# A change to a kernel

A Trainium2 kernel in raw Bass. Each change is traced through the code before it is run; then its result is given, and at the end why.

## The inputs

From the reference program:

~~~python
D_MODEL = 1024
BATCH = 1
SEQ = 2048
DEPTH = 1
D_MIX = D_MODEL
D_ATTN = D_MIX // 2
D_POOL = D_MIX - D_ATTN
HEAD_DIM = 64
N_Q_HEADS = D_ATTN // HEAD_DIM
N_KV_HEADS = 2
Q_PER_KV = N_Q_HEADS // N_KV_HEADS
D_KV = N_KV_HEADS * HEAD_DIM
WINDOW = 128
BLOCK = 128
N_BUCKETS = 32
MAX_DISTANCE = 128
POOL_WINDOWS = (2, 4, 8, 16)
N_POOL_GROUPS = len(POOL_WINDOWS)
POOL_GROUP = D_POOL // N_POOL_GROUPS
D_IN = 2 * D_ATTN + 2 * D_KV + 2 * D_POOL
EPS = 1e-6
NEG = -1e30
D_A = D_MODEL
D_B = D_MODEL
D_MIX_2 = D_A + D_B
N_GROUPS_A = 8
N_HEADS_B = 8
HEAD_DIM_B = D_B // N_HEADS_B
CHUNK = 128
SHORT_CONV = 3
FILTER_EMB = 33
FILTER_HIDDEN = 64
DECAY_TARGET = 1e-2
FAST_DECAY_PCT = 0.3
SLOW_DECAY_PCT = 1.5
D_IN_2 = 4 * D_A + 3 * D_B
_drawn_inputs = setup_inputs
def setup_inputs(seed=0):
    out = dict(first_inputs(seed))
    for name, value in second_inputs(seed + 1).items():
        if name != "x":
            out[name + "_2"] = value
    return out
def setup_inputs(seed=0):
    import zlib
    import numpy as np
    out = dict(_drawn_inputs(seed))
    spreads = {}
    factors = {'attn_sink': 8.0,
     'conv_b_2': 200.0,
     'filt_w1_2': 179.26,
     'filt_b1_2': 200.0,
     'filt_freq1_2': 200.0,
     'filt_w2_2': 168.854,
     'filt_b2_2': 200.0,
     'filt_freq2_2': 200.0,
     'filt_w3_2': 164.152,
     'filt_b3_2': 200.0,
     'filt_freq3_2': 200.0,
     'filt_w_out_2': 157.571,
     'sgu_norm_w_2': 11.095,
     'sgu_norm_b_2': 27.904,
     'sgu_b_2': 5.165,
     'conv_w_2': 2.972,
     'hyena_skip_2': 3.103}
    for name, (base, spread) in spreads.items():
        noise = np.random.default_rng([zlib.crc32(name.encode()), seed]).standard_normal(out[name].shape)
        drawn = base * np.exp(spread * noise) if base else spread * noise
        out[name] = __import__('jax').numpy.asarray(drawn.astype(out[name].dtype))
    for name, factor in factors.items():
        out[name] = (out[name] * factor).astype(out[name].dtype)
    return out
~~~

## The kernel

This version passes the check below. Parts that the changes do not touch are left out, as marked.

~~~python
import math
from contextlib import ExitStack
import concourse.bass as bass
import numpy as np
from concourse import mybir
F32 = mybir.dt.float32
F32R = mybir.dt.float32r
ALU = mybir.AluOpType
ACT = mybir.ActivationFunctionType
AX_X = mybir.AxisListType.X
P = 128
D = 1024
S = 2048
KD = D // P
# ... lines 15 to 45 left out
def filter_row(eng, dst, src, rows, r, loaded):
    k, n = (0, 0) if r == 0 else ((r + 2) // 3, (r + 2) % 3)
    for half in range(2):
        row = bass.AP(src.tensor, (n * rows + k) * S + 1024 * half, [[0, HID], [1, 1024]])
        eng.dma_start(dst[HID * half:HID * half + HID], row).then_inc(loaded, 16)
# ... lines 51 to 104 left out
def first_block(nc, ctx, A, M, WOH, WOL, FH, FL, PS, kept, x1_d, h1_d, h2_d, wv_d):
# ... lines 106 to 253 left out
    def first_sync(sp, ahead_of_last, behind_mix, behind_stores):
        xt = A["x"].rearrange("o (i p) d -> p (o i) d", p=P)
        def tokens(c):
            chunk = slice(X_CHUNKS[c], X_CHUNKS[c + 1])
# ... lines 258 to 275 left out
        for half in range(2):
            p = slice(HID * half, HID * half + HID)
            sp.dma_start(W1[p, 0], A["filt_w1_2"]).then_inc(const_in, 16)
            sp.dma_start(VEC[p], A["filt_vec"]).then_inc(const_in, 16)
        for j, (kind, g, e0) in enumerate(tiles1):
            if j == 0:
                continue
            if 5 <= j < 9:
                h = slice((j - 5) * REL_HEADS, (j - 4) * REL_HEADS)
# ... lines 285 to 340 left out
        for half in range(2):
            p = slice(HID * half, HID * half + HID)
# ... lines 343 to 366 left out
    def first_scalar(s, ahead_of_scale, ahead_of_square, behind_square):
# ... lines 368 to 429 left out
        def features_high(i):
            s.wait_ge(attn_done, 2 * i + 2)
            s.wait_ge(pt_in[i % 2], 16 * (i // 2 + 1))
            if i >= 2:
                s.wait_ge(mix_done, i - 1)
            s.activation(FH[:, i % 2, 0:4], GA[:, :, P * i:P * i + P], ACT.Copy).then_inc(fh_done, 1)
            s.activation(FH[:, i % 2, 4:8], FL[:, i % 2, 4:8].bitcast(F32), ACT.Copy).then_inc(fh_done, 1)
# ... lines 437 to 444 left out
        for st, (n, g) in enumerate(STEPS):
# ... lines 446 to 457 left out
            if st == len(STEPS) - 2:
                s.wait_ge(wo_in, 16 * KD)
                s.wait_ge(scores_done, len(STEPS))
                features_high(0)
                weights_high(0)
        weights_high(1)
        features_high(1)
        for k in range(2, KD):
            weights_high(k)
        for i in range(NT):
# ... lines 468 to 474 left out
            if i + 2 < NT:
                features_high(i + 2)
# ... lines 477 to 495 left out
    def first_vector(v, ahead_of_last):
# ... lines 497 to 613 left out
        def features_low(i):
            v.wait_ge(fh_done, 2 * i + 2)
            v.tensor_tensor(FL[:, i % 2, 0:4], GA[:, :, P * i:P * i + P], FH[:, i % 2, 0:4].bitcast(F32), ALU.subtract)
            v.tensor_tensor(FL[:, i % 2, 4:8], FL[:, i % 2, 4:8].bitcast(F32), FH[:, i % 2, 4:8].bitcast(F32),
                            ALU.subtract).then_inc(fl_done, 1)
        gate(len(STEPS) - 2)
        features_low(0)
# ... lines 621 to 623 left out
        features_low(1)
# ... lines 625 to 630 left out
        for i in range(NT):
# ... lines 632 to 645 left out
            if i + 2 < NT:
                features_low(i + 2)
# ... lines 648 to 834 left out
CH = 256
NCH = D // CH
CC_WORDS = 2 * CH + 32
class Kept:
    def __init__(self, ctx, nc):
# ... lines 840 to 846 left out
        self.ya_stored = [sem("ya_stored%d" % i) for i in range(2)]
        self.y_in = [sem("y_in%d" % i) for i in range(2)]
# ... lines 849 to 852 left out
        self.yh_done = sem("yh_done")
        self.yl_done = sem("yl_done")
EARLY_OPS = 39
def first_layer(v, link, x, vec, bufs, first, last):
# ... lines 857 to 875 left out
    def pair_sum(s_, e, n, part, t, tmp):
        stt(s_, n, -part, t, MUL, ADD)
# ... lines 878 to 880 left out
        stt(tmp, n, -part, tmp, MUL, SUB)
# ... lines 882 to 984 left out
def second_inputs(nc, A, PS, first, first_ctx, CC, HP, kept, h1_d, h2_d, vn_d, bi_d, u_d, gx_d, yb_d, wv_d):
    with ExitStack() as outer:
# ... lines 987 to 1011 left out
        WR = region(6144, 2, 1024)
# ... lines 1013 to 1033 left out
        def row_load(eng, r):
            if r >= 4:
                eng.wait_ge(row_used, r - 3)
            filter_row(eng, ROWS[r % 4], h1_d, HID, r, row_in[r % 4])
# ... lines 1038 to 1063 left out
        def weight_load(eng, w):
            e0 = tiles[weights[w]][2]
            eng.dma_start(WR[:, w % 2].rearrange("p (k e) -> p k e", e=P), wv2[:, :, e0:e0 + P]).then_inc(wr_in[w % 2], 16)
        with ExitStack() as ctx:
# ... lines 1068 to 1087 left out
            def values_sync(sp):
# ... lines 1089 to 1106 left out
                def filter_constants():
                    for half in range(2):
                        p = slice(HID * half, HID * half + HID)
# ... lines 1110 to 1172 left out
            def values_scalar(s_, ahead_of_last):
# ... lines 1174 to 1183 left out
                def features_high(i):
                    s_.wait_ge(hh_in[i % 4], 16 * (i // 4 + 1))
                    if i == 4:
                        s_.wait_ge(first.h1_done, 1)
                    elif i == 8:
                        s_.wait_ge(first.h1_stored, 32)
                        s_.wait_ge(first.hs_transposed, NT)
                    elif i == 12:
                        s_.wait_ge(first.ht_stored, 16 * NT)
                    s_.activation(HX[:, high_at(i)], raw(i), ACT.Copy).then_inc(high_done, 1)
                def ahead_of_scale():
                    values_high(0)
                    features_high(0)
                    features_high(1)
                def ahead_of_square():
                    values_high(1)
                def behind_square():
                    values_high(2)
                    features_high(2)
                    values_high(3)
                    features_high(3)
                first.scalar(s_, ahead_of_scale, ahead_of_square, behind_square)
                features_high(4)
                for s in range(STEPS):
                    if s + 5 < NT:
                        features_high(s + 5)
# ... lines 1210 to 1220 left out
            def values_vector(v, ahead_of_last):
# ... lines 1222 to 1231 left out
                def features_low(i):
                    v.wait_ge(high_done, i + 1)
                    v.tensor_tensor(HX[:, low_at(i)], raw(i), HX[:, high_at(i)].bitcast(F32), ALU.subtract).then_inc(low_done, 1)
                def first_split():
                    values_low(0)
                    features_low(0)
                    features_low(1)
                    values_low(1)
                    values_low(2)
                    features_low(2)
                    values_low(3)
                    features_low(3)
                first.vector(v, first_split)
                for s in range(STEPS):
# ... lines 1246 to 1270 left out
                    if s + 4 < NT:
                        features_low(s + 4)
# ... lines 1273 to 1348 left out
        with ExitStack() as ctx:
# ... lines 1350 to 1383 left out
            def low_ready(eng, w):
                if w < 2:
                    eng.wait_ge(wl_done, NV + w + 1)
                else:
                    eng.wait_ge(low_added, 16 * (w - 1))
# ... lines 1389 to 1392 left out
            def _(sp):
# ... lines 1394 to 1407 left out
                for j, (kind, n, _) in enumerate(tiles):
                    if kind == "u":
                        sp.wait_ge(sgu_done, n + 1)
                        sp.dma_start(yb_d[n], AB[n % 2]).then_inc(yb_stored[n % 2], 16)
# ... lines 1412 to 1449 left out
            def _(s):
# ... lines 1451 to 1460 left out
                for j, (kind, n, _) in enumerate(tiles):
# ... lines 1462 to 1483 left out
                    elif (kind, n) == LAST_TILE:
                        w = CW[:, 8 * CONV.index(kind) + n]
                        s.wait_ge(gx_stored, 16 * (n + 1))
                        for half in range(2):
                            s.wait_ge(last_half_done, half + 1)
                            part = slice(1024 * half, 1024 * half + 1024)
                            s.activation(AB[0][:, part], ps[:, part], ACT.Identity, bias=w[:, 3:4], scale=w[:, 1:2]).then_inc(last_evac, 1)
# ... lines 1491 to 1592 left out
            def _(t):
# ... lines 1594 to 1604 left out
                for j, (kind, n, _) in enumerate(tiles):
# ... lines 1606 to 1615 left out
                    elif kind == "third":
                        t.wait_ge(h2_done, 1)
                        for side in range(2):
                            for c in range(NTC):
                                p = slice(HID * (c // 2), HID * (c // 2) + HID)
# ... lines 1621 to 1646 left out
def reduce_angle(link, v, x, out, tmp):
    link(v.tensor_scalar(tmp, x, float(np.float32(0.5 / math.pi)), MAGIC, ALU.mult, ALU.add))
    link(v.tensor_scalar(tmp, tmp, MAGIC, None, ALU.subtract))
    for i, part in enumerate(TWO_PI):
        dst = out if i == len(TWO_PI) - 1 else x
        link(v.scalar_tensor_tensor(out=dst, in0=tmp, scalar=-part, in1=x, op0=ALU.mult, op1=ALU.add))
# ... lines 1653 to 1657 left out
def long_convolution(nc, A, CC, HP, KX, M, PS, kept, L, gx_d, u_d, ya_d, yb_d):
    with ExitStack() as ctx:
# ... lines 1660 to 1687 left out
        LAST = 2 * NCH - 1
        GX_LAST = region_of(HP, 0, 2, S // 2)
        YR, WR, GP = late_regions(KX)
# ... lines 1691 to 1706 left out
        def lag_of(cc):
            return 2 if cc == NCH - 1 else 1
# ... lines 1709 to 1746 left out
        gx_last_in = sem("gx_last_in")
        gx_used = sem("gx_used")
        skipped = sem("skipped")
        ya_done = sem("ya_done")
        ya_stored = kept.ya_stored
        block = ctx.enter_context(nc.Block())
        @block.sync
        def _(sp):
            def chunk_constants(cc):
                c0 = CH * cc
                if cc >= 2:
                    sp.wait_ge(k_weighted, 16 * (cc - 1))
                for d in range(2):
                    sp.dma_start(WOC[cc % 2][HID * d:HID * d + HID],
                                 A["filt_w_out_2"][:, D * d + c0:D * d + c0 + CH]).then_inc(chunk_in[cc % 2], 16)
            def channels_in(ug):
                if ug:
                    sp.wait_ge(utr_done, 4 * ug)
                sp.dma_start(UIN, u_d[ug]).then_inc(uin_in, 16)
            def gate_in(ug):
                if ug == LAST:
                    sp.wait_ge(utr_done, 4 * LAST + 4)
                elif ug:
                    sp.wait_ge(ya_stored[(ug - 1) % 2], 16 * ((ug + 1) // 2))
                sp.dma_start(gated(ug), u_d[ug]).then_inc(gu_last_in if ug == LAST else gu_in, 16)
            def gate_half(n):
                ug, half = n // 2, n % 2
                if ug == LAST:
                    sp.wait_ge(kgen_done, 16 * NCH)
                elif n >= 2:
                    sp.wait_ge(gx_used, n - 1)
                sp.dma_start(gate_part(n), gx_d[ug][:, 1024 * half:1024 * half + 1024]).then_inc(gx_last_in if ug == LAST else gx_in[half], 16)
            def gated_out(ug):
                sp.wait_ge(ya_done, ug + 1)
                sp.dma_start(ya_d[ug], gated(ug)).then_inc(ya_stored[ug % 2], 16)
            sp.wait_ge(kept.u_stored, 128)
            channels_in(0)
            for dst, name in ((AF, "c_fwd"), (AFU.rearrange("p a b -> p (a b)"), "c_fwd_u"), (AI, "c_inv"),
                              (SKIP, "hyena_skip_2"), (IDENT, "c_ident")):
                sp.dma_start(dst, A[name]).then_inc(const2_in, 16)
            sp.dma_start(M[:, 0:8192], A["c_fft"]).then_inc(fc_in, 16)
            chunk_constants(1)
            channels_in(1)
            sp.wait_ge(kept.gx_stored, 128)
            for cc in range(NCH):
                gate_in(2 * cc)
                gate_half(4 * cc)
                gate_half(4 * cc + 1)
                if cc + 1 < NCH:
                    if cc + 2 < NCH:
                        chunk_constants(cc + 2)
                    channels_in(2 * cc + 2)
                    channels_in(2 * cc + 3)
                    gate_half(4 * cc + 2)
                    gated_out(2 * cc)
                    gate_in(2 * cc + 1)
                    gate_half(4 * cc + 3)
                    gated_out(2 * cc + 1)
            gate_in(LAST)
            gate_half(2 * LAST)
            gate_half(2 * LAST + 1)
# ... lines 1808 to 1822 stand in the diff
                sp.wait_ge(kept.wl_done, n - W_SLOTS + 1)
                late_weights(sp, A, WR, n, kept.wo_in)
            sp.wait_ge(ya_stored[0], 16 * NCH)
        @block.gpsimd
        def _(g):
            def absolute_added(kq):
                if kq < 16 or kq % 16 == 0:
                    return
                g.wait_ge(kabs_done, kq + 1)
                if sums_before(kq):
                    g.wait_ge(kabs_summed, 16 * sums_before(kq))
                g.dma_start(KSUM, KABS[kq % 2], accum_op=ALU.add).then_inc(kabs_summed, 16)
            for kq in range(16, 16 * NCH):
                g.wait_ge(k_weighted, kq - 3)
                g.dma_start(DEC[kq % 4], A["c_decay"][kq - 16]).then_inc(decay_in[kq % 4], 16)
                absolute_added(kq - 4)
            for kq in range(16 * NCH - 4, 16 * NCH):
                absolute_added(kq)
        @block.scalar
        def _(s):
            def decays(kq):
                if kq == 0:
                    s.wait_ge(kept.first_in, 64)
                if kq >= 4:
                    s.wait_ge(k_weighted, kq - 3)
                for x in range(2):
                    s.activation(DEC[kq % 4][:, CH * x:CH * x + CH], DELTA, ACT.Exp,
                                 scale=TNEG[:, 2 * kq + x:2 * kq + x + 1]).then_inc(decay_done, 1)
            def absolute(kq):
                cc, j = kq // 16, kq % 16
                s.wait_ge(k_weighted, kq + 1)
                out = KB[cc % 2][:, 512 * j:512 * j + 512]
                if j == 0:
                    if cc:
                        s.wait_ge(l1_done, cc)
                    s.activation(KSUM, out, ACT.Abs).then_inc(kabs_done, 1)
                else:
                    if cc == 0 and j > 2:
                        s.wait_ge(kabs_added, j - 2)
                    elif cc and j <= 2:
                        s.wait_ge(kabs_added, 15)
                        if cc > 1:
                            s.wait_ge(kabs_summed, 16 * 15 * (cc - 1))
                    elif cc:
                        s.wait_ge(kabs_summed, 16 * (sums_before(kq) - 1))
                    s.activation(KABS[j % 2], out, ACT.Abs).then_inc(kabs_done, 1)
            def inputs_out(ug):
                for q in range(4):
                    n = 4 * ug + q
                    s.wait_ge(utr_done, n + 1)
                    if q == 0 and ug:
                        s.wait_ge(au_done, 8 * ug)
                    s.activation(UIP[:, 2 * q:2 * q + 2], PS[:, q % 2, :].rearrange("p (a y c) -> p a y c", a=2, y=2),
                                 ACT.Copy).then_inc(ui_done, 1)
            def skip(ug):
                if ug == LAST:
                    s.wait_ge(gu_last_in, 16)
                else:
                    s.wait_ge(gu_in, 16 * (ug + 1))
                s.activation(gated(ug), gated(ug), ACT.Copy, scale=SKIP[:, ug:ug + 1]).then_inc(skipped, 1)
            def inverse_out(n):
                s.wait_ge(inv_done, n + 1)
                s.activation(UTB[:, n % 16], PS[:, 6, :].rearrange("p (y c) -> p y c", y=2), ACT.Copy).then_inc(z_done, 1)
            decays(0)
            for kq in range(16):
                if kq < 15:
                    decays(kq + 1)
                absolute(kq)
            s.wait_ge(const2_in, 16 * 5)
            inputs_out(0)
            inputs_out(1)
            for cc in range(NCH):
                for p in range(16):
                    n = 16 * cc + p
                    bank, ks = banks_of(n)[0], KS[:, p % 3]
                    s.wait_ge(kf_done, n + 1)
                    if n >= 3:
                        s.wait_ge(pm_done, n - 2)
                    for to in range(2):
                        s.activation(ks[HID * to:HID * to + HID, 0], PS[0:HID, bank, :], ACT.Copy).then_inc(ks_done, 1)
                    for to in range(2):
                        s.activation(ks[HID * to:HID * to + HID, 1], PS[HID:P, bank, :], ACT.Copy,
                                     scale=1.0 - 2.0 * to).then_inc(ks_done, 1)
                    if p == 0:
                        s.wait_ge(ks_done, ks_count(n) - 1)
                        s.activation(ks[0:1, 1, 0:CH], PS[HID:HID + 1, bank, 0:CH], ACT.Copy, scale=-1.0).then_inc(ks_done, 1)
                    if p >= lag_of(cc):
                        inverse_out(n - lag_of(cc))
                    if p:
                        if cc + 1 < NCH:
# ... lines 1913 to 1919 stand in the diff
                    weights_high(s, kept, L, 0)
                    weights_high(s, kept, L, 1)
                    inverse_out(16 * cc + 15)
                    s.wait_ge(pm_done, 64)
                    weights_high(s, kept, L, 2)
                    skip(2 * cc)
                    weights_high(s, kept, L, 3)
                    skip(2 * cc + 1)
                    for n in range(4, W_EARLY):
                        weights_high(s, kept, L, n)
                    continue
                absolute(16 * cc + 31)
                for n in range(16 * cc + 16 - lag_of(cc), 16 * cc + 16):
                    inverse_out(n)
                skip(2 * cc)
                inputs_out(2 * cc + 2)
                inputs_out(2 * cc + 3)
                skip(2 * cc + 1)
        @block.vector
        def _(v):
            v.memset(ONES, 1.0).then_inc(ones_set, 1)
            def weighted(kq):
                cc, j = kq // 16, kq % 16
                v.wait_ge(kgen_done, kq + 1)
                if cc:
                    v.wait_ge(decay_in[kq % 4], 16 * ((kq - 16) // 4 + 1))
                else:
                    v.wait_ge(decay_done, 2 * kq + 2)
                if j == 0 and cc >= 2:
                    v.wait_ge(ia_done, 8 * (cc - 1))
                out = KB[cc % 2][:, 512 * j:512 * j + 512]
                v.tensor_tensor(out.rearrange("p (c x) -> p x c", x=2), PS[:, sample_bank(kq), :].rearrange("p (x c) -> p x c", x=2),
                                DEC[kq % 4].rearrange("p (x c) -> p x c", x=2), ALU.mult).then_inc(k_weighted, 1)
            def summed(kq):
                j = kq
                if j:
                    v.wait_ge(kabs_done, kq + 1)
                    if j > 1:
                        v.wait_ge(kabs_added, j - 1)
                    v.tensor_tensor(KSUM, KSUM, KABS[j % 2], ALU.add).then_inc(kabs_added, 1)
            def filter_turned(cc, groups):
                for g in groups:
                    n = 16 * cc + g
                    if g == 0:
                        v.wait_ge(kabs_done, 16 * cc + 16)
                    v.wait_ge(ak_done, n + 1)
                    v.transpose(KTC[cc % 2][:, 16 * g:16 * g + 16], PS[:, n % 4, :]).then_inc(kt_done, 1)
            def inputs_turned(ug):
                ct = ug % 2
                for g in range(4):
                    n = 4 * ug + g
                    v.wait_ge(au_done, 2 * n + 2)
                    if g == 0 and ct == 0 and ug:
                        v.wait_ge(it_done, 2 * ug)
                    v.transpose(UTC[:, P * ct + 32 * g:P * ct + 32 * g + 32],
                                PS[:, 2 * (g % 2):2 * (g % 2) + 2, :].rearrange("p x (c i) -> p c x i", i=16)).then_inc(ut_done, 1)
            def outputs_turned(ug, halves=(0, 1)):
                cc, ct = ug // 2, ug % 2
                v.wait_ge(z_done, 16 * cc + 16)
                for h in halves:
                    c = P * ct + 64 * h
                    v.transpose(KTC[cc % 2][:, c:c + 64], UTC[:, c:c + 64]).then_inc(it_done, 1)
            def norm(cc):
                v.wait_ge(l1_done, cc + 1)
                for ct in range(2):
                    v.tensor_scalar(RL[:, cc % 2, ct:ct + 1], PS[:, 6 + ct, 0:1], 1e-6, None, ALU.add).then_inc(l1_read, 1)
                v.wait_ge(l1_read, 2 * cc + 2)
                v.reciprocal(RL[:, cc % 2], RL[:, cc % 2]).then_inc(rl_done, 1)
            def gate(ug):
                cc = ug // 2
                v.wait_ge(rl_done, cc + 1)
                v.wait_ge(skipped, ug + 1)
                gu = gated(ug).rearrange("p (m i) -> p i m", i=32)
                for q in range(4):
                    v.wait_ge(ia_done, 4 * ug + q + 1)
                    v.scalar_tensor_tensor(out=gu[:, 8 * q:8 * q + 8], in0=PS[:, 4 + q, :].rearrange("p (i m) -> p i m", m=64),
                                           scalar=RL[:, cc % 2, ug % 2:ug % 2 + 1], in1=gu[:, 8 * q:8 * q + 8],
                                           op0=ALU.mult, op1=ALU.add).then_inc(yc_done, 1)
            def gate_product(ug):
                v.wait_ge(yc_done, 4 * ug + 4)
                for half in range(2):
                    if ug == LAST:
                        v.wait_ge(gx_last_in, 32)
                    else:
                        v.wait_ge(gx_in[half], 16 * (ug + 1))
                    part = gated(ug)[:, 1024 * half:1024 * half + 1024]
                    ins = v.tensor_tensor(part, part, gate_part(2 * ug + half), ALU.mult).then_inc(gx_used, 1)
                v.wait_ge(gx_used, 2 * ug + 2)
                v.sem_inc(ya_done, 1)
            for kq in range(16):
                weighted(kq)
                if kq > 1:
                    summed(kq - 2)
            filter_turned(0, range(0, 1))
            summed(14)
            filter_turned(0, range(1, 2))
            summed(15)
            filter_turned(0, range(2, 16))
            norm(0)
            inputs_turned(0)
            inputs_turned(1)
            for cc in range(NCH):
                for p in range(16):
                    n = 16 * cc + p
                    u, ks = PS[:, banks_of(n)[1], :], KS[:, p % 3]
                    v.wait_ge(uf_done, n + 1)
                    v.wait_ge(ks_done, ks_count(n))
                    if n:
                        v.wait_ge(y_done, n)
                    v.tensor_tensor(PM[:, 0], u, ks[:, 0], ALU.mult)
                    v.tensor_tensor(PM[0:HID, 1], u[HID:P], ks[0:HID, 1], ALU.mult)
                    v.tensor_tensor(PM[HID:P, 1], u[0:HID], ks[HID:P, 1], ALU.mult).then_inc(pm_done, 1)
                    v.wait_ge(pm_done, n + 1)
                    v.tensor_tensor(UTB[:, p], PM[:, 0].rearrange("p (y c) -> p y c", y=2),
                                    PM[:, 1].rearrange("p (y c) -> p y c", y=2), ALU.subtract).then_inc(y_done, 1)
# ... lines 2035 to 2041 stand in the diff
                    outputs_turned(2 * cc)
                    weights_low(v, kept, L, 2)
                    outputs_turned(2 * cc + 1)
                    weights_low(v, kept, L, 3)
                    gate(2 * cc)
                    gate_product(2 * cc)
                    gate(2 * cc + 1)
                    gate_product(2 * cc + 1)
                    for n in range(4, W_EARLY):
                        weights_low(v, kept, L, n)
                    continue
                if cc + 1 < NCH:
                    filter_turned(cc + 1, range(0, 6))
                    outputs_turned(2 * cc, (0,))
                    filter_turned(cc + 1, range(6, 11))
                    outputs_turned(2 * cc, (1,))
                    filter_turned(cc + 1, range(11, 16))
                    norm(cc + 1)
                outputs_turned(2 * cc + 1)
                gate(2 * cc)
                if cc + 1 < NCH:
                    inputs_turned(2 * cc + 2)
                gate_product(2 * cc)
                if cc + 1 < NCH:
                    inputs_turned(2 * cc + 3)
                gate(2 * cc + 1)
                gate_product(2 * cc + 1)
        @block.tensor
        def _(t):
            h3 = H3.rearrange("p (m i) -> p i m", i=32)
            u16 = UIN.rearrange("p (k i) -> p i k", i=16)
            def generate(kq):
                cc, j = kq // 16, kq % 16
                if j == 0:
                    if cc:
                        t.wait_ge(chunk_in[cc % 2], 32 * ((cc + 1) // 2))
                    else:
                        t.wait_ge(kept.first_in, 64)
                if kq >= 16:
                    t.wait_ge(k_weighted, kq)
                elif kq >= 2:
                    t.wait_ge(k_weighted, kq - 1)
                if j == 0 and cc >= 2:
                    t.wait_ge(yc_done, 8 * (cc - 1))
                if j == 0 and cc:
                    t.wait_ge(l1_read, 2 * cc)
                for x in range(2):
                    for d in range(2):
                        p = slice(HID * d, HID * d + HID)
                        ins = t.matmul(PS[p, sample_bank(kq), CH * x:CH * x + CH], h3[p, 2 * j + x], WOC[cc % 2][p],
                                       start=True, stop=True)
                ins.then_inc(kgen_done, 1)
            def filter_first(cc):
                t.wait_ge(k_weighted, 16 * cc + 16)
                if cc:
                    t.wait_ge(pm_done, 16 * cc)
                for g in range(16):
                    n = 16 * cc + g
                    if g >= 4:
                        t.wait_ge(kt_done, n - 3)
# ... lines 2102 to 2152 left out
            def second_stage(cc):
# ... lines 2154 to 2166 left out
                for p in range(16):
# ... lines 2168 to 2172 left out
                    if cc + 1 < NCH:
                        generate(n + 16)
                for n in range(16 * cc + 16 - lag_of(cc), 16 * cc + 16):
                    inverse(n)
            def inverse_first(ug):
                cc, ct = ug // 2, ug % 2
                t.wait_ge(it_done, 2 * ug + 2)
                t.wait_ge(z_done, 16 * cc + 16)
                t.wait_ge(l1_read, 2 * cc + (4 if cc + 1 < NCH else 2))
                it = KTB[cc % 2]
                for q in range(4):
                    if ct:
                        t.wait_ge(yc_done, 4 * ug - 3 + q)
                    for x in range(8):
                        i = 8 * q + x
                        ins = t.matmul(PS[:, 4 + q, HID * x:HID * x + HID], it[:, i // 2, i % 2, P * ct:P * ct + P], AI,
                                       start=True, stop=True)
                    ins.then_inc(ia_done, 1)
            for kq in range(16):
                generate(kq)
            t.wait_ge(const2_in, 16 * 5)
            filter_first(0)
            inputs_turn(0)
            inputs_first(0)
            inputs_turn(1)
            inputs_first(1)
            t.wait_ge(fc_in, 16)
            for cc in range(NCH):
                second_stage(cc)
                if cc + 1 == NCH:
                    t.wait_ge(pm_done, 64)
                    first_products(t, kept, L, PS, 0)
                    first_products(t, kept, L, PS, 1)
                    inverse_first(2 * cc)
                    first_products(t, kept, L, PS, 2)
                    inverse_first(2 * cc + 1)
                    for n in range(3, W_EARLY - 1):
                        first_products(t, kept, L, PS, n)
                    continue
                if cc + 1 < NCH:
                    filter_first(cc + 1)
                    inputs_turn(2 * cc + 2)
                inverse_first(2 * cc)
                if cc + 1 < NCH:
                    inputs_first(2 * cc + 2)
                    inputs_turn(2 * cc + 3)
                inverse_first(2 * cc + 1)
                if cc + 1 < NCH:
                    inputs_first(2 * cc + 3)
KY = 2 * KD
W_SLOTS = 3
W_ORDER = list(range(KD, KY)) + list(range(KD))
W_EARLY = 6
ROWS_BEHIND = 3
W_AT = ([2048 * n for n in range(10)] + [25600 + 2048 * n for n in range(4)] + [38912, None])
YH_AT, YL_AT = (34816, 36864), (21504, 23552)
class Late:
    def __init__(self, nc, KX):
        at = [(w, w + 1024) if w is not None else (33792, 20480) for w in W_AT]
        self.WH = [placed(nc, "WH_%d" % n, h, [D], F32R) if h else on_top(nc, "WH_%d" % n, [D], F32R) for n, (h, _) in enumerate(at)]
        self.WL = [placed(nc, "WL_%d" % n, l, [D], F32R) for n, (_, l) in enumerate(at)]
        self.YH = [placed(nc, "YH_%d" % i, YH_AT[i], [KY, P], F32R) for i in range(2)]
        self.YL = [placed(nc, "YL_%d" % i, YL_AT[i], [KY, P], F32R) for i in range(2)]
# ... lines 2236 to 2250 stand in the diff
    s.activation(L.WH[n][:, :], L.WR[:, n % W_SLOTS], ACT.Copy).then_inc(kept.wh_done, 1)
# ... lines 2252 to 2257 stand in the diff
    wh, wl = (w[n][:, TC * half:TC * half + TC] for w in (L.WH, L.WL))
    dst = PS[:, 2 * (i % 4) + half, :]
    t.matmul(dst, yh, wh, start=(n == 0), stop=False)
    t.matmul(dst, yl, wh, start=False, stop=False)
    return t.matmul(dst, yh, wl, start=False, stop=(n == KY - 1))
# ... lines 2263 to 2274 stand in the diff
    return region_of(KX, 0, 2, KY, P), region_of(KX, 2 * KY * P, W_SLOTS, D), region_of(KX, 2 * KY * P + W_SLOTS * D, D)
def output(nc, A, HP, PS, kept, L, x1_d, ya_d, yb_d, out, o_stored):
    with ExitStack() as ctx:
        def sem(name):
            return ctx.enter_context(nc.semaphore(name))
        def sbuf(name, shape, dtype):
            return ctx.enter_context(nc.sbuf_tensor(name, [P] + shape, dtype))
        YR, WR, GP = L.YR, L.WR, L.GP
        X1, JUNK = WR[:, 0:2], WR[:, 2]
        O = region_of(HP, 0, 2, D)
        SSQ, NEGH = placed(nc, "SSQ", 41984, [NT], F32), placed(nc, "NEGH", 41984 + NT, [1], F32)
        wo_in, y_in = kept.wo_in, kept.y_in
        wl_done, yh_done, yl_done = kept.wl_done, kept.yh_done, kept.yl_done
        x1_in = [sem("x1_in%d" % i) for i in range(2)]
        mm_done = sem("mm4_done")
        ssq_done = sem("ssq4_done")
        pool_step = sem("pool4_step")
        rstd_done = sem("rstd4_done")
        scaled = sem("scaled4")
        o_done = sem("o_done")
        block = ctx.enter_context(nc.Block())
# ... lines 2296 to 2310 stand in the diff
            for i in range(NT + 1):
                b = i % 2
                if i < NT:
                    if i >= 2:
                        sp.wait_ge(o_done, i - 1)
# ... lines 2316 to 2322 stand in the diff
            for b in range(2):
                sp.wait_ge(o_stored[b], 16 * NT // 2)
        @block.gpsimd
        def _(g):
            g.memset(NEGH[:], -0.5).then_inc(pool_step, 1)
            for i in range(NT):
                g.wait_ge(ssq_done, i + 1)
                g.tensor_scalar(SSQ[:, i:i + 1], SSQ[:, i:i + 1], 1.0 / D, EPS, ALU.mult, ALU.add).then_inc(pool_step, 1)
                g.wait_ge(pool_step, i + 2)
                g.tensor_tensor(SSQ[:, i:i + 1], SSQ[:, i:i + 1], NEGH[:], ALU.pow).then_inc(rstd_done, 1)
# ... lines 2333 to 2345 stand in the diff
                s.wait_ge(mm_done, i + 1)
                if i + 2 < NT:
                    tile_high(i + 2)
                if i:
                    s.wait_ge(ssq_done, i)
                ps = PS[:, 2 * (i % 4):2 * (i % 4) + 2, :].rearrange("p a b -> p (a b)")
                s.activation(JUNK, ps, ACT.Square, accum_out=SSQ[:, i:i + 1]).then_inc(ssq_done, 1)
# ... lines 2353 to 2364 stand in the diff
                b = i % 2
                ps = PS[:, 2 * (i % 4):2 * (i % 4) + 2, :].rearrange("p a b -> p (a b)")
                if i + 2 < NT:
                    tile_low(i + 2)
                v.wait_ge(rstd_done, i + 1)
                if i >= 2:
                    v.wait_ge(o_stored[b], 16 * (i // 2))
                v.scalar_tensor_tensor(out=O[:, b], in0=ps, scalar=SSQ[:, i:i + 1], in1=GP, op0=ALU.mult,
                                       op1=ALU.mult).then_inc(scaled, 1)
                v.wait_ge(scaled, i + 1)
                v.wait_ge(x1_in[b], 16 * (i // 2 + 1))
                v.tensor_tensor(O[:, b], O[:, b], X1[:, b], ALU.add).then_inc(o_done, 1)
        @block.tensor
# ... lines 2378 to 2384 stand in the diff
                    ins.then_inc(mm_done, 1)
            for n in range(W_EARLY - 1, KY + ROWS_BEHIND):
                if n < KY:
                    row(0, n)
# ... lines 2389 to 2395 stand in the diff
                    for n in range(KY):
                        ins = product(t, L, PS, i, n, half)
                ins.then_inc(mm_done, 1)
def build(nc, A, out):
    with ExitStack() as ctx:
        PS = ctx.enter_context(nc.psum_tensor("PS", [P, 8, 512], F32))
        x1_d = scratch(nc, "x1_scratch", (S, D))
        vn_d = scratch(nc, "vn_scratch", (S, D))
        h1_d = scratch(nc, "h1_scratch", (3, HID, S))
        gx_d = scratch(nc, "gx_scratch", (8, P, S))
        yb_d = scratch(nc, "yb_scratch", (8, P, S))
        u_d = scratch(nc, "u_scratch", (8, P, S))
        ya_d = scratch(nc, "ya_scratch", (8, P, S))
        o_stored = [ctx.enter_context(nc.semaphore("o_stored%d" % i)) for i in range(2)]
        h2_d = scratch(nc, "h2_scratch", (NT, P, KD * P))
        bi_d = scratch(nc, "bi_scratch", (8, P, P))
        kept = Kept(ctx, nc)
        WOH, WOL = placed(nc, "WOH", WOH_AT, [KD, D], F32R), placed(nc, "WOL", WOL_AT, [KD, D], F32R)
        wv_d = scratch(nc, "wv_scratch", (D, TC))
        M = on_top(nc, "M1", [M_WORDS], F32)
        FH, FL = (placed(nc, name, M_WORDS + 2 * KD * P * i, [2, KD, P], F32R) for i, name in enumerate(("FH", "FL")))
        first_ctx = ExitStack()
        first = first_block(nc, first_ctx, A, M, WOH, WOL, FH, FL, PS, kept, x1_d, h1_d, h2_d, wv_d)
        with nc.sbuf_tensor("CC", [P, CC_WORDS], F32) as CC, nc.sbuf_tensor("HP", [P, S], F32) as HP:
            second_inputs(nc, A, PS, first, first_ctx, CC, HP, kept, h1_d, h2_d, vn_d, bi_d, u_d, gx_d, yb_d, wv_d)
            KX = placed(nc, "KX", 42252, [32 * CH], F32)
            L = Late(nc, KX)
            with nc.sbuf_tensor("M3", [P, 42252], F32) as M:
                long_convolution(nc, A, CC, HP, KX, M, PS, kept, L, gx_d, u_d, ya_d, yb_d)
            output(nc, A, HP, PS, kept, L, x1_d, ya_d, yb_d, out, o_stored)
def t5_buckets():
    rel = np.arange(-255, 256)
    n = np.abs(rel)
    nf = np.maximum(n, 1).astype(np.float32)
    big = 8 + (np.log(nf / np.float32(8)) / np.float32(math.log(16.0)) * np.float32(8)).astype(np.int32)
    b = np.where(rel > 0, 16, 0) + np.where(n < 8, n, np.minimum(big, 15))
    onehot = (np.arange(32)[:, None] == b[None, :]) & (n <= P)[None, :]
    mask = np.where(n <= P, 0.0, -1e30)
    return onehot.astype(np.float32), np.broadcast_to(mask, (H, REL)).astype(np.float32).copy()
def fft_constants():
    N = 2 * S
    b = np.arange(32)
    n1 = np.arange(64)[:, None]
    c64 = np.zeros((64, 2, 32))
    c64[:, 0] = np.cos(2 * np.pi * n1 * b / 64)
    c64[:, 1] = -np.sin(2 * np.pi * n1 * b / 64)
    c64[:, 1, 0] = (-1.0) ** n1[:, 0]
    fwd = np.zeros((2, 32, 2, 2, 2, 32))
    for s in range(2):
        fwd[:, :, s, s] = c64.reshape(2, 32, 2, 32)
    inv64 = np.linalg.inv(c64.reshape(64, 64))
    inva = np.zeros((2, 2, 32, 32, 2))
    for s in range(2):
        inva[s, :, :, :, s] = inv64[:, :32].reshape(2, 32, 32)
    k2 = np.arange(64)
    n2 = np.arange(32)[None, :] + 32 * np.arange(2)[:, None]
    strips, inverse = [], []
    for bb in range(32):
        re = np.zeros((2, 2, 32, 64))
        im = np.zeros((2, 2, 32, 64))
# ... lines 2456 to 2491 left out
def constants():
# ... lines 2493 to 2513 left out
    later = c["c_delta"].reshape(NCH, 1, 1, 1, CH)[1:]
# ... lines 2515 to 2517 left out
def heads_paired(a, first, axis):
    a = np.array(a)
    at = np.concatenate([np.arange(HD) + first + HD * h for h in HEAD_ORDER])
    to = [slice(None)] * a.ndim
    to[axis] = slice(first, first + H * HD)
# ... lines 2523 to 2556 left out
~~~

## The check

Each version is built for the chip and then run in the instruction-level simulator with its race detector on. The run must end, and the outputs must be finite and agree with the reference within bounds. A version can fail by a data race, a semaphore race, a deadlock, NaN or inf, wrong values, a read of memory that it has not written, or a refusal by the build. The simulator fills memory that was never written with NaN and refuses most reads of bytes that still belong to an earlier tile. The race detector takes semaphore waits and drains, with what follows from them, as order. Queue order serves between TensorE's matmuls and transposes, except in the row-tile case below; on another engine it does not order a compute instruction's write after an earlier compute instruction's read, whatever the distance. It also counts as data races, when nothing orders them, two engines on one PSUM bank and 32-partition quadrant, reads included; two matmuls from different row tiles of one tiling mode into one bank and quadrant; and two Pool instructions in which different Q7 cores both read or both write the same 16 partitions, the cores being counted from each operand's start partition. A wait on an engine's compute instruction covers its earlier compute instructions. Most reads of SBUF or PSUM bytes last written under another tensor's name are refused, padding included.

## Change 1, to the kernel above

~~~diff
--- before.py
+++ after.py
@@ -1808,15 +1808,20 @@
             sp.wait_ge(ia_done, 4 * (LAST - 1))
             for b in range(2):
                 sp.wait_ge(kept.yb_stored[b], 64)
-            late_features(sp, YR, yb_d, 1, 0, kept.y_in)
+            late_features(sp, YR, yb_d, 0, 0, kept.y_in)
             late_weights(sp, A, WR, 0, kept.wo_in)
-            late_features(sp, YR, yb_d, 1, 1, kept.y_in)
+            late_features(sp, YR, yb_d, 0, 1, kept.y_in)
             for n in range(1, W_SLOTS):
                 late_weights(sp, A, WR, n, kept.wo_in)
             sp.dma_start(GP, A["post_norm_w_2"].partition_broadcast(P)).then_inc(kept.gp_in, 16)
             for n in range(W_SLOTS, 7):
                 sp.wait_ge(kept.wl_done, n - W_SLOTS + 1)
                 late_weights(sp, A, WR, n, kept.wo_in)
+            for b in range(2):
+                sp.wait_ge(ya_stored[b], 16 * (NCH - 1))
+            for i in range(2):
+                sp.wait_ge(kept.y_in[i], 16)
+                late_features(sp, YR, ya_d, 1, i, kept.y_in)
             gated_out(LAST - 1)
             gated_out(LAST)
             for n in range(7, 9):
@@ -1913,7 +1918,7 @@
                             absolute(n + 15)
                         elif p in (12, 13):
                             s.wait_ge(au_done, 64)
-                            features_high(s, kept, L, p - 12, 1)
+                            features_high(s, kept, L, p - 12, 0)
                 if cc + 1 == NCH:
                     s.wait_ge(uf_done, 64)
                     inverse_out(16 * cc + 14)
@@ -2035,7 +2040,7 @@
                     if cc + 1 < NCH:
                         weighted(n + 16)
                     elif p in (13, 14):
-                        features_low(v, kept, L, p - 13, 1)
+                        features_low(v, kept, L, p - 13, 0)
                 if cc + 1 == NCH:
                     weights_low(v, kept, L, 0)
                     weights_low(v, kept, L, 1)
@@ -2236,15 +2241,17 @@
         self.YR, self.WR, self.GP = late_regions(KX)
 def place_of(i, k):
     return (k + KD * (i % 2)) % KY
-def part_of(i, half):
-    return slice(place_of(i, KD * half), place_of(i, KD * half) + KD)
-def features_high(s, kept, L, i, half):
-    s.wait_ge(kept.y_in[i], 32 - 16 * half)
-    part = part_of(i, half)
+GROUPS_OF = (slice(KD, KY), slice(0, KD - 2), slice(KD - 2, KD))
+def part_of(i, part):
+    groups = GROUPS_OF[part]
+    return slice(place_of(i, groups.start), place_of(i, groups.start) + groups.stop - groups.start)
+def features_high(s, kept, L, i, n):
+    s.wait_ge(kept.y_in[i], 16 * (n + 1))
+    part = part_of(i, n)
     s.activation(L.YH[i][:, part], L.YR[:, i, part], ACT.Copy).then_inc(kept.yh_done, 1)
-def features_low(v, kept, L, i, half):
-    v.wait_ge(kept.yh_done, 2 - 2 * half + i + 1)
-    part = part_of(i, half)
+def features_low(v, kept, L, i, n):
+    v.wait_ge(kept.yh_done, 2 * n + i + 1)
+    part = part_of(i, n)
     v.tensor_tensor(L.YL[i][:, part], L.YR[:, i, part], L.YH[i][:, part].bitcast(F32), ALU.subtract).then_inc(kept.yl_done, 1)
 def weights_high(s, kept, L, n):
     s.wait_ge(kept.wo_in[n % W_SLOTS], 16 * (n // W_SLOTS + 1))
@@ -2252,6 +2259,8 @@
 def weights_low(v, kept, L, n):
     v.wait_ge(kept.wh_done, n + 1)
     v.tensor_tensor(L.WL[n][:, :], L.WR[:, n % W_SLOTS], L.WH[n][:, :].bitcast(F32), ALU.subtract).then_inc(kept.wl_done, 1)
+def part_with(n):
+    return 0 if n < KD else 1 if n < KY - 2 else 2
 def product(t, L, PS, i, n, half):
     at = place_of(i, W_ORDER[n])
     yh, yl = L.YH[i % 2][:, at], L.YL[i % 2][:, at]
@@ -2263,12 +2272,13 @@
 def first_products(t, kept, L, PS, n):
     t.wait_ge(kept.wl_done, n + 1)
     for i in range(2):
-        t.wait_ge(kept.yl_done, 2 * (n // KD) + i + 1)
+        t.wait_ge(kept.yl_done, 2 * part_with(n) + i + 1)
         for half in range(2):
             ins = product(t, L, PS, i, n, half)
     return ins
-def late_features(eng, YR, yd, half, i, landed):
-    eng.dma_start(YR[:, i % 2, part_of(i, half)], yd.rearrange("k p t -> p k t")[:, :, P * i:P * i + P]).then_inc(landed[i % 2], 16)
+def late_features(eng, YR, yd, n, i, landed):
+    groups = slice(0, KD) if n == 0 else GROUPS_OF[n]
+    eng.dma_start(YR[:, i % 2, part_of(i, n)], yd.rearrange("k p t -> p k t")[:, groups, P * i:P * i + P]).then_inc(landed[i % 2], 16)
 def late_weights(eng, A, WR, n, landed):
     eng.dma_start(WR[:, n % W_SLOTS], A["w_out_2"].rearrange("(k p) e -> k p e", p=P)[W_ORDER[n]]).then_inc(landed[n % W_SLOTS], 16)
 def late_regions(KX):
@@ -2296,15 +2306,18 @@
         @block.sync
         def _(sp):
             def features(i):
-                late_features(sp, YR, ya_d, 0, i, y_in)
-                late_features(sp, YR, yb_d, 1, i, y_in)
+                for groups, yd in ((slice(0, KD), ya_d), (slice(KD, KY), yb_d)):
+                    part = slice(place_of(i, groups.start), place_of(i, groups.start) + KD)
+                    sp.dma_start(YR[:, i % 2, part], yd.rearrange("k p t -> p k t")[:, :, P * i:P * i + P]).then_inc(y_in[i % 2], 16)
             for b in range(2):
                 sp.wait_ge(kept.ya_stored[b], 16 * NCH)
             for i in range(2):
-                late_features(sp, YR, ya_d, 0, i, y_in)
+                sp.wait_ge(y_in[i], 32)
+                late_features(sp, YR, ya_d, 2, i, y_in)
             for n in range(9, KY):
                 sp.wait_ge(wl_done, n - W_SLOTS + 1)
                 late_weights(sp, A, WR, n, wo_in)
+            sp.wait_ge(yl_done, 6)
             for i in (2, 3):
                 features(i)
             sp.wait_ge(wl_done, KY)
@@ -2316,7 +2329,7 @@
                     sp.dma_start(X1[:, b], x1_d[P * i:P * i + P]).then_inc(x1_in[b], 16)
                 if i:
                     if 4 <= i + 2 < NT:
-                        sp.wait_ge(yl_done, i + 3)
+                        sp.wait_ge(yl_done, i + 5)
                         features(i + 2)
                     sp.wait_ge(o_done, i)
                     sp.dma_start(out[0, P * (i - 1):P * i], O[:, (i - 1) % 2]).then_inc(o_stored[(i - 1) % 2], 16)
@@ -2333,13 +2346,13 @@
         @block.scalar
         def _(s):
             def tile_high(i):
-                s.wait_ge(y_in[i % 2], 32 * (i // 2 + 1))
+                s.wait_ge(y_in[i % 2], 32 * (i // 2 + 1) + 16)
                 s.wait_ge(mm_done, i - 1)
                 s.activation(L.YH[i % 2][:, :], YR[:, i % 2], ACT.Copy).then_inc(yh_done, 1)
             for n in range(W_EARLY, KY):
-                if n == KD:
+                if part_with(n) != part_with(n - 1):
                     for i in range(2):
-                        features_high(s, kept, L, i, 0)
+                        features_high(s, kept, L, i, part_with(n))
                 weights_high(s, kept, L, n)
             s.wait_ge(wl_done, KY)
             for i in range(NT):
@@ -2353,12 +2366,12 @@
         @block.vector
         def _(v):
             def tile_low(i):
-                v.wait_ge(yh_done, i + 3)
+                v.wait_ge(yh_done, i + 5)
                 v.tensor_tensor(L.YL[i % 2][:, :], YR[:, i % 2], L.YH[i % 2][:, :].bitcast(F32), ALU.subtract).then_inc(yl_done, 1)
             for n in range(W_EARLY, KY):
-                if n == KD:
+                if part_with(n) != part_with(n - 1):
                     for i in range(2):
-                        features_low(v, kept, L, i, 0)
+                        features_low(v, kept, L, i, part_with(n))
                 weights_low(v, kept, L, n)
             v.wait_ge(kept.gp_in, 16)
             for i in range(NT):
@@ -2378,7 +2391,7 @@
         def _(t):
             def row(i, n):
                 t.wait_ge(wl_done, n + 1)
-                t.wait_ge(yl_done, 2 * (n // KD) + i + 1)
+                t.wait_ge(yl_done, 2 * part_with(n) + i + 1)
                 for half in range(2):
                     ins = product(t, L, PS, i, n, half)
                 if n == KY - 1:
@@ -2389,7 +2402,7 @@
                 if n - ROWS_BEHIND >= W_EARLY - 1:
                     row(1, n - ROWS_BEHIND)
             for i in range(2, NT):
-                t.wait_ge(yl_done, i + 3)
+                t.wait_ge(yl_done, i + 5)
                 if i >= 4:
                     t.wait_ge(scaled, i - 3)
                 for half in range(2):
~~~

### Trace

1. The hunks in order.
 - Sync, long convolution: the early yb load becomes part 0. New waits `ya_stored[b] >= 16 * (NCH - 1)` and `y_in[i] >= 16`, then a load of part 1 from ya_d, all ahead of `gated_out(LAST - 1)`.
 - Scalar and vector, last chunk: argument 1 becomes 0.
 - Helpers: `GROUPS_OF`, `part_of`, new thresholds on y_in and yh_done, `part_with`, and `late_features` with a group slice.
 - Output sync: a local `features`, part 2 loads behind `y_in[i] >= 32`, a wait `yl_done >= 6`, and i + 3 becomes i + 5.
 - Output scalar, vector and tensor: splits at changes of `part_with`, and shifted thresholds.

2. Shapes. KD = 8, KY = 16, NCH = 4, LAST = 7. `GROUPS_OF` is 8:16, 0:6, 6:8. `place_of(i, k)` is (k + 8(i % 2)) % 16. For i = 0 the parts sit at places 8:16, 0:6, 6:8; for i = 1 at 0:8, 8:14, 14:16. No slice wraps, and each slot is covered once. The sources are yb_d[0:8], ya_d[0:6] and ya_d[6:8], since `groups = slice(0, KD) if n == 0`. Lengths 8, 6 and 2 match on both sides of each DMA. Dim 0 is the partition on the SBUF side, as the Trainium skill requires of an SBUF access.

3. Does the weight order agree with the parts? `W_ORDER` is 8..15, then 0..7. Rows n = 0..7 use groups 8..15 (part 0), n = 8..13 groups 0..5 (part 1), n = 14, 15 groups 6, 7 (part 2). `part_with` returns 0 for n < 8, 1 for n < 14, else 2. The map is exact.

4. Is ya_d[0:6] stored before part 1 reads it? `gated_out` runs inside the loop for cc = 0..2, so ug = 0..5: three stores on each `ya_stored`, 48 each. The wait is 16 * 3 = 48 on both. Stores 6 and 7 are issued later by the same sync stream, after this wait, so no other increment can fill the count. The skill says only the full sum shows that all the data landed, and 48 is the full sum here. The later stores of ya_d[6] and ya_d[7] touch other rows.

5. Can the new wait hang? It needs stores already issued, which need no later sync instruction to finish. `y_in[i] >= 16` needs the part 0 load, issued earlier in the same stream. `gated_out(6)` therefore follows after finite time; no cycle arises.

6. Are the destination bytes free? Part 1 writes YR words 0:768 and 3072:3840 of KX, earlier than before. Old early loads used 1024:3072, WR 4096:7168 and GP 7168:8192. So words 0:1024 and 3072:4096 are newly touched inside this block. What lies there? The line that binds KB to KX is left out. KX holds 32 * CH = 8192 words, exactly 16 blocks of 512 in `KB[cc % 2][:, 512 * j:...]`, and the sync wait `ia_done >= 4 * (LAST - 1)` = 24 stands ahead. That count means inverse_first for ug 0..5 is complete, hence every read of the chunk-2 buffer: `it = KTB[cc % 2]` is read over all i and both ct. The earlier scalar reads by `absolute` are behind it too: `filter_turned` waits `kabs_done >= 16 * cc + 16` at g = 0, and its results lead on to ia_done. Blocks j = 0, 1, 6, 7 are ordered like the others. Nothing printed places another buffer in those words; gated(LAST)'s load waits for utr_done, and GX_LAST is in HP.

7. YH and YL in the long convolution. Calls with part 0 give places 8:16 of slot 0 and 0:8 of slot 1, the same bytes as the old half 1. Thresholds: y_in 16, yh_done 0 + i + 1. Identical to the old ones.

8. Counts on y_in. Part 0 brings 16, part 1 brings 32, part 2 brings 48. Sync issues part 1 only after seeing 16 and part 2 only after `sp.wait_ge(y_in[i], 32)`. So the scalar waits for 16 and 32 cannot be met by a mixture of loads. For 48, the next increments come from `features(2)` and `features(3)`, issued after `yl_done >= 6`, which follows the scalar's own waits through yh_done. Two loads share the sem in `features`, but the only wait on them is the sum: tile 2 waits 32 * 2 + 16 = 80 = 48 + 32. Tile 15 waits 32 * 8 + 16 = 272 = 48 + 7 * 32.

9. Output, first rows. Scalar runs n = 6, 7, then at n = 8 part 1 for i = 0, 1, and at n = 14 part 2. At n = 6 `part_with(5)` is also 0, so nothing is repeated. yh_done becomes 3, 4, 5, 6; vector waits 2n + i + 1 = 3, 4, 5, 6. yl_done follows in the same order, and `row` waits 2 * part + i + 1. Row (0, 8) waits for 3, row (1, 14) for 6. Both name the increment that wrote the row's YL, and YH is behind it.

10. Is YR overwritten early by `features(2)`? The weight loop's last wait is wl_done 13, which covers weights_low(12) only, whereas part 2 is split at n = 14. The suspicion is a load over places 6:8 while they are still read. `sp.wait_ge(yl_done, 6)` closes it: it follows the last vector read, which itself follows the last scalar read.

11. Does that wait hang? It needs part 2 and weights up to 13. Sync has issued weight 15 by then, needing wl_done 13, which comes from weights 0..12. Weight n waits for wl_done n - 2, so the pipeline moves on without tiles 2 and 3.

12. Steady tiles. Tile j >= 2 is yh_done and yl_done number j + 5. tile_low waits i + 5, tensor waits i + 5, and reloading slot i % 2 by `features(i + 2)` waits i + 5: tile 2 gives 7, tile 13 gives 18. All three moved by the same two. `tile_high` keeps `mm_done >= i - 1` before YH is overwritten, and yh_done passes that order to YL.

13. Operands: copies and subtracts change only in length, and all stay in SBUF. Parts 0, 1 and 2 are all written by DMA under KX's region before being read, and tiles 0 and 1 fill all 16 places of YH and YL before the rows that use them.

14. Weighing. No certain fault appears. The riskiest new access is the part 1 load into YR words 0:768 and 3072:3840 during the last chunk, closed by `sp.wait_ge(ia_done, 4 * (LAST - 1))` with the binding of KX unseen; its source is closed by the `ya_stored` wait for 48. A pass is expected; a data race on KX would be the next candidate.

Verdict before the run: it passes the check (chance of passing: 91 in 100).

### Result

The version passed the check.

## Why change 1 passed

A near version failed with a semaphore race:

~~~text
SemaphoreRace: Activation (I-17699) waits for semaphore $113 y_in0 >= 16, which can be met by SP (I-16625) (incremented it to 16) and also by SP (I-16633) (incremented it to 32): on hardware the wait may pass after either.
~~~

From that version to this one:

~~~diff
--- before.py
+++ after.py
@@ -1815,11 +1815,12 @@
                 late_weights(sp, A, WR, n, kept.wo_in)
             sp.dma_start(GP, A["post_norm_w_2"].partition_broadcast(P)).then_inc(kept.gp_in, 16)
+            for n in range(W_SLOTS, 7):
+                sp.wait_ge(kept.wl_done, n - W_SLOTS + 1)
+                late_weights(sp, A, WR, n, kept.wo_in)
             for b in range(2):
                 sp.wait_ge(ya_stored[b], 16 * (NCH - 1))
             for i in range(2):
+                sp.wait_ge(kept.y_in[i], 16)
                 late_features(sp, YR, ya_d, 1, i, kept.y_in)
-            for n in range(W_SLOTS, 7):
-                sp.wait_ge(kept.wl_done, n - W_SLOTS + 1)
-                late_weights(sp, A, WR, n, kept.wo_in)
             gated_out(LAST - 1)
             gated_out(LAST)
@@ -2312,8 +2313,10 @@
                 sp.wait_ge(kept.ya_stored[b], 16 * NCH)
             for i in range(2):
+                sp.wait_ge(y_in[i], 32)
                 late_features(sp, YR, ya_d, 2, i, y_in)
             for n in range(9, KY):
                 sp.wait_ge(wl_done, n - W_SLOTS + 1)
                 late_weights(sp, A, WR, n, wo_in)
+            sp.wait_ge(yl_done, 6)
             for i in (2, 3):
                 features(i)
~~~

The change splits the first `ya_d` load of each `YR` slot in two, so that with the early `yb_d` load three DMAs fill the slot and count on one semaphore, `y_in[i]`. The place most easily broken is scalar's `s.wait_ge(kept.y_in[i], 16 * (n + 1))` for n = 0, a wait for 16 on a semaphore that the part 1 load also raises.

The near version issued the part 0 and part 1 loads from SP with only the `ya_stored` waits between them, and so without waiting for part 0 to land or to be read. Its message names this: `y_in0 >= 16` "can be met by SP (I-16625)" and "also by SP (I-16633) (incremented it to 32)". Likely these are part 0 and part 1 of slot 0.

The added `sp.wait_ge(kept.y_in[i], 16)` keeps part 1 from being issued until part 0 has landed. `sp.wait_ge(y_in[i], 32)` does the same ahead of part 2. `sp.wait_ge(yl_done, 6)` holds back `features(2)` and `features(3)`, which add to the same counts and overwrite `YR`. What this version would do without these last two is not run.

The rule comes from the message and from the Trainium skill's DMA page: two DMAs in flight on one semaphore can fill a threshold together before the first has fully landed. Moving the weight loop ahead also puts part 1 behind scalar's wait for 16: vector raises `wl_done` only after its `features_low` of part 0, which waits on `yh_done` from scalar's `features_high`. Neither repair was run without the other.

The trace in hindsight. The forecast was right. Step 8 decided it: part 1 is issued "only after seeing 16" and part 2 behind 32, which is the protection whose absence the message reports. Step 10 correctly found that `wl_done` 13 covers only `weights_low(12)`, so `yl_done` 6 is needed.

Step 6 is false where it says "words 0:1024 and 3072:4096 are newly touched inside this block": part 1 touches 0:768 and 3072:3840, as the step's own first sentence has it, and part 2 is loaded in the output block.

Step 6 also rests on the left-out binding of KB to KX. The pass shows no race or stale-tile read there in the simulator; it settles nothing about the chip.

To carry over. When a change splits a load into several DMAs on one semaphore and a consumer waits for an intermediate count, check that the next load is ordered after that count has been reached, as by a wait of the issuing engine for it, or after the consumer's wait.
